# A change to a kernel

A Trainium2 kernel in Tile. Each change is traced through the code before it is run; then its result is given, and at the end why.

## The inputs

From the reference program:

~~~python
D_MODEL = 1024
BATCH = 1
SEQ = 2048
DEPTH = 1
D_INNER = D_MODEL
HEAD_DIM = 64
N_HEADS = D_INNER // HEAD_DIM
N_MIXERS = 2
GRID_W = 64
NA_ROWS = 8
NA_COLS = 16
NA_QBLOCK = 16
NA_KBLOCK = NA_QBLOCK + NA_COLS
DIL_PAIRS = ((128, 1), (512, 4), (2048, 16))
N_DIL_GROUPS = len(DIL_PAIRS)
RMS_EPS = 1e-6
NEG_INF = -1e30
kernel_name = "hybrid_natten_dilated_encoder"
_drawn_inputs = setup_inputs
def setup_inputs(seed: int = 0) -> dict:
    key = jax.random.key(seed)
    ks = jax.random.split(key, 10)
    f32 = jnp.float32
    n_in_a = 4 * D_INNER
    n_in_b = (3 * N_DIL_GROUPS + 1) * D_INNER
    return {
        "x": jax.random.normal(ks[0], (BATCH, SEQ, D_MODEL), f32),
        "norm_0": 1.0 + 0.02 * jax.random.normal(ks[1], (D_MODEL,), f32),
        "w_in_0": jax.random.normal(ks[2], (D_MODEL, n_in_a), f32) * D_MODEL ** -0.5,
        "rpb_0": 0.02 * jax.random.normal(ks[3], (N_HEADS, 2 * NA_ROWS - 1, 2 * NA_COLS - 1), f32),
        "w_out_0": jax.random.normal(ks[4], (D_INNER, D_MODEL), f32) * D_INNER ** -0.5,
        "norm_1": 1.0 + 0.02 * jax.random.normal(ks[5], (D_MODEL,), f32),
        "w_in_1": jax.random.normal(ks[6], (D_MODEL, n_in_b), f32) * D_MODEL ** -0.5,
        "w_out_1": jax.random.normal(ks[7], (D_INNER, D_MODEL), f32) * D_INNER ** -0.5,
        "norm_f": 1.0 + 0.02 * jax.random.normal(ks[8], (D_MODEL,), f32),
    }
def setup_inputs(seed=0):
    import zlib
    import numpy as np
    out = dict(_drawn_inputs(seed))
    spreads = {}
    factors = {'norm_0': 8.0, 'rpb_0': 24.106, 'norm_f': 8.985}
    for name, (base, spread) in spreads.items():
        noise = np.random.default_rng([zlib.crc32(name.encode()), seed]).standard_normal(out[name].shape)
        drawn = base * np.exp(spread * noise) if base else spread * noise
        out[name] = __import__('jax').numpy.asarray(drawn.astype(out[name].dtype))
    for name, factor in factors.items():
        out[name] = (out[name] * factor).astype(out[name].dtype)
    return out
~~~

## The kernel

This version passes the check below. Parts that the changes do not touch are left out, as marked.

~~~python
from contextlib import ExitStack
import numpy as np
import concourse.bass as bass
import concourse.tile as tile
from concourse import mybir
from concourse._compat import with_exitstack
from concourse.masks import make_identity
F32 = mybir.dt.float32
F32R = mybir.dt.float32r
BF16 = mybir.dt.bfloat16
I32 = mybir.dt.int32
AF = mybir.ActivationFunctionType
OP = mybir.AluOpType
PSUM = bass.MemoryType.PSUM
DRAM = bass.MemoryType.DRAM
S, D, H, HD = 2048, 1024, 16, 64
ROWS, GW, KH, KW = 32, 64, 8, 16
NK = D // 128
NU = 4 * D // 256
NP = H // 2
# ... lines 21 to 26 left out
KEY_ROWS = [(0, 11), (4, 19), (12, 27), (20, 32)]
KEY_COLS = [(0, 24), (8, 40), (24, 56), (40, 64)]
ROW_TYPE = [0, 1, 1, 2]
# ... lines 30 to 33 left out
MASK_ALL = sum(sum(n) for n in MASK_N[:2])
LAST_ALL = sum(MASK_N[2])
KINDS = {"q": 0, "k": 4, "v": 8, "g": 12}
def mask_table():
    out = []
    for t, (u0, u1) in enumerate(TYPE_ROWS):
        T = (0, 1, 3)[t]
        for c, (v0, v1) in enumerate(TYPE_COLS):
            C = (0, 1, 3)[c]
            half, qr, col, strip, kr, kc = np.ogrid[:2, T * 8:T * 8 + 8, :8, :(v1 - v0) // 8, T * 8 + u0:T * 8 + u1, :8]
            qc = C * 16 + half * 8 + col
            kc = C * 16 + v0 + strip * 8 + kc
            rs = np.clip(qr - KH // 2, 0, ROWS - KH)
            cs = np.clip(qc - KW // 2, 0, GW - KW)
            ok = (kr >= rs) & (kr < rs + KH) & (kc >= cs) & (kc < cs + KW)
            out.append(np.where(ok, 0.0, NEG).astype(np.float32).reshape(128, -1))
    return np.concatenate(out, axis=1)
def strips(C):
    out = []
    for s in range(KEY_COLS[C][0] // 8, KEY_COLS[C][1] // 8):
        halves = [h for h in range(2) if abs(2 * C + h - s) <= 1]
        out.append((s, s - KEY_COLS[C][0] // 8, halves[0] * 64, len(halves) * 64))
    return out
@with_exitstack
def build(ctx, tc, x, xr, xt, wg, rpb, last, w_out, n0, nf, masks, out):
# ... lines 59 to 63 left out
    k_lo = [dram.tile([128, S], F32, name=f"k_lo{p}") for p in range(NP)]
    sgd = [dram.tile([128, S], F32, name=f"sgd{p}") for p in range(NP)]
    vd = [dram.tile([4, S, 128], F32, name=f"vd{u}") for u in range(2)]
    ogd = [dram.tile([128, 4, NP, 128], F32, name=f"ogd{T}") for T in range(4)]
    def pool(name, bufs):
        p = ctx.enter_context(tc.tile_pool(name=name, bufs=bufs))
        return lambda shape, dt, nm: p.tile(shape, dt, name=nm, tag=name)
    one = ctx.enter_context(tc.tile_pool(name="one", bufs=1))
    xs = pool("xs", 32)
# ... lines 73 to 79 stand in the diff
        if not vhalf:
            t = vp([128, 1024], dt, nm)
            vhalf.extend((t[:, :512], t[:, 512:]))
        return vhalf.pop(0)
# ... lines 84 to 92 stand in the diff
    tiny = ctx.enter_context(tc.tile_pool(name="tiny", bufs=6))
    banks = ctx.enter_context(tc.tile_pool(name="banks", bufs=8, space=PSUM))
    def bank(n, name):
        return banks.tile([128, n], F32, name=name, tag="bank")
    ident = one.tile([128, 128], F32, name="ident")
    make_identity(nc, ident)
    ones = one.tile([128, 128], F32, name="ones")
    nc.vector.memset(ones, 1.0)
    onesr = one.tile([128, 128], F32R, name="onesr")
# ... lines 102 to 104 left out
    accs = [one.tile([128, 512], F32, name=f"acc{i}") for i in range(2)]
    nc.sync.dma_start(g0, n0)
    def rsqrt(y, m, n):
        h = tiny.tile([128, 8], I32, name="h")[:, :n]
        a = tiny.tile([128, 8], F32, name="a")[:, :n]
        nc.vector.tensor_scalar(h, m.bitcast(I32), 1, None, op0=OP.arith_shift_right)
        nc.vector.tensor_scalar(y.bitcast(I32), h, -1, 0x5F3759DF, op0=OP.mult, op1=OP.add)
        for _ in range(3):
            nc.vector.tensor_tensor(a, y, y, OP.mult)
            nc.vector.scalar_tensor_tensor(a, a, -0.5, m, op0=OP.mult, op1=OP.mult)
            nc.vector.scalar_tensor_tensor(y, a, 1.5, y, op0=OP.add, op1=OP.mult)
    MK = []
    def load_masks():
        MK.append(mkp([128, MASK_ALL], BF16, "mk"))
# ... lines 119 to 123 left out
    def load_item(it):
# ... lines 125 to 129 left out
        elif kind == "w":
# ... lines 131 to 133 left out
    def use_item(it):
        kind, a, b = it
        state["event"] = clock[0]
        t = raws.pop(it)
# ... lines 138 to 140 left out
        elif kind == "w":
            u, ph = a
            if KINDS["v"] <= u < KINDS["g"]:
                t = t.rearrange("p (k c) -> p k c", c=256)
                a = u // 2 * 2, ph
# ... lines 146 to 148 left out
                s = slice(u % 2 * 256, u % 2 * 256 + 256)
# ... lines 150 to 153 left out
            nc.scalar.activation(h, t, AF.Copy)
            nc.vector.tensor_tensor(l, t, h.bitcast(F32), OP.subtract)
        else:
            h, l = xs([128, 512], F32R, "woh"), xs([128, 512], F32R, "wol")
            woh[a, b], wol[a, b] = h, l
            nc.scalar.activation(h, t, AF.Copy)
            nc.vector.tensor_tensor(l, t, h.bitcast(F32), OP.subtract)
    rows = {}
    def square(t, half, tile_):
        c = t // 4
        if c not in rows:
            rows[c] = tiny.tile([128, 8], F32, name="ss")
        i = 2 * (t % 4) + half
        nc.scalar.activation(tile_, tile_, AF.Square, accum_out=rows[c][:, i:i + 1])
    def stats(c):
        ss = rows.pop(c)
        m = tiny.tile([128, 8], F32, name="m")[:, :4]
        nc.vector.tensor_tensor(m, ss[:, 0:8:2], ss[:, 1:8:2], OP.add)
        nc.vector.tensor_scalar(m, m, 1.0 / D, EPS, op0=OP.mult, op1=OP.add)
        rsqrt(rt[:, 4 * c:4 * c + 4], m, 4)
    dgs = {}
    def diagonal(c):
        dg = ev([128, 512], F32, "dg")
        for i in range(4):
            nc.vector.tensor_scalar(dg[:, i * 128:(i + 1) * 128], ident, rt[:, 4 * c + i:4 * c + i + 1], None,
# ... lines 179 to 199 left out
    units_two = [(k, j) for j in range(2) for k in "kqg"]
# ... lines 201 to 203 left out
    for n, (k, j, ph, c) in enumerate(halves):
# ... lines 205 to 209 left out
    for n, (k, j, ph, c) in enumerate(halves):
# ... lines 211 to 237 left out
    quiet = [False]
    def consume(n, asked=False):
        for _ in range(n):
# ... lines 241 to 281 left out
    def give(kind, hp, c, t, bank_=False):
        while sum(e[1][0] in "kqg" for e in later) > 1:
# ... lines 284 to 286 left out
        to, at = (lambda o: lay(kind, o), of(kind, t)) if bank_ else (lambda o: o, t)
# ... lines 288 to 325 left out
        nc.scalar.activation(v, p, AF.Copy, scale=rt[:, t:t + 1] if t < 8 else 1.0)
# ... lines 327 to 333 left out
    def seven_products(us, c0, X1, also):
        seq = [(n, P) for n in range(len(us)) for P in order7]
        last = len(us) - 1
# ... lines 337 to 353 left out
        def product(n, P):
            if P in (1, 6, 5):
                B[n, P] = bank(512, "pp")
                for Q in {1: (2,), 6: (7, 4), 5: (3,)}[P]:
                    B[n, Q] = B[n, P]
            x, t = X1[uses[P][1]], F.pop((n, P))
            for k in range(4):
                c = slice(k * 128, k * 128 + 128)
                for m in range(3):
                    nc.tensor.matmul(B[n, P], t[:, int(m == 2), c], x[k][int(m == 1)],
                                     start=P in (1, 6, 5) and k == 0 and m == 0, stop=k == 3 and m == 2,
                                     skip_group_check=True)
                    due(1)
# ... lines 367 to 370 left out
        def add(n, i, P):
# ... lines 372 to 381 left out
        def ahead(i, lead=6):
            n, j = divmod(i, 7)
            if j == 5 and n + 2 <= last:
                for f in ("A21", "A22", "A11"):
                    load_w(n + 2, f)
            if j == 0 and n + 1 <= last:
# ... lines 388 to 392 left out
            if f and n + 1 <= last:
                sum_(n + 1, f)
        def run():
            then = []
            for i, (n, P) in enumerate(seq):
                product(n, P)
# ... lines 399 to 402 left out
                elif P == 6:
                    add(n, "2", 6)
                elif P == 2:
                    if c0 == 0:
                        evac(kind, 2 * j, c0, B[n, 2], then)
                    else:
                        then.append(lambda kind=kind, j=j, p=B[n, 2]: give(kind, 2 * j, c0, p, True))
                elif P == 7:
                    add(n, "3", 7)
                elif P == 5:
                    out_(n, 1, c0 + 1, 5, U[n, "3"], then)
                elif P == 4:
                    out_(n, 1, c0, 4, U[n, 1], then)
                elif P == 3:
# ... lines 417 to 420 left out
                also(n - last, i - 7 * n)
# ... lines 422 to 427 left out
    def load_x(c0, f, k, to):
        r, c = int(f[1]) - 1, int(f[2]) - 1 + c0
        nc.sync.dma_start(to, xt[(4 * r + k) * 128:(4 * r + k + 1) * 128, c * 512:(c + 1) * 512])
    def normed(f, c, k, t):
        nc.vector.scalar_tensor_tensor(t, t, gain(f, k), rb[c], op0=OP.mult, op1=OP.mult)
    def split_to(h, l, t, scale):
        if scale is None:
            nc.scalar.activation(h, t, AF.Copy)
            nc.vector.tensor_tensor(l, t, h.bitcast(F32), OP.subtract)
        else:
            nc.scalar.activation(h, t, AF.Copy, scale=scale)
            nc.vector.scalar_tensor_tensor(l, t, scale, h.bitcast(F32), op0=OP.mult, op1=OP.subtract)
    VR, W = {}, {}
    def load_v0(u, a, b, t=None, cols=slice(0, 512)):
        key = u, a, b
        if key not in VR:
            VR[key] = t or raw([128, 512], F32, "raw")
        o = 512 * b
        nc.sync.dma_start(VR[key][:, cols], wg[KINDS["v"] + 2 * u + a, :, o + cols.start:o + cols.stop])
    def split_v(u, a, b, ks=(0, 1)):
# ... lines 448 to 450 left out
        s, k = slice(a * 256, a * 256 + 256), slice(ks[0], ks[-1] + 1)
        h, l = W[u, b][0][:, k, s], W[u, b][1][:, k, s]
        nc.scalar.activation(h, t[:, k], AF.Copy)
        nc.vector.tensor_tensor(l, t[:, k], h.bitcast(F32), OP.subtract)
        if (a, ks[-1]) == (1, 1):
            for a in range(2):
                del VR[u, a, b]
    ps = {}
    def values_of(X1, u, ts, ks):
        for t in ts:
            if ks[0] == 0:
                ps[t] = bank(512, "pv")
        for k in ks:
            x = X1["B%d%d" % (k // 4 + 1, ts[0] // 4 % 2 + 1)][k % 4]
            h, l = W[u, k // 2][0][:, k % 2], W[u, k // 2][1][:, k % 2]
            for m, (a, b) in enumerate(((x[0], h), (x[0], l), (x[1], h))):
                for t in ts:
# ... lines 468 to 473 stand in the diff
    def stage_one():
        us = [("k", j) for j in range(4)] + [(k, j) for j in range(4) for k in "qg"]
        X1 = {f: [(xs([128, 512], F32R, "h"), xs([128, 512], F32R, "l")) for _ in range(4)]
# ... lines 477 to 493 stand in the diff
            for t, j in hs:
                rows_in[t, j] = mp([128, 512], F32, "row")
                nc.sync.dma_start(rows_in[t, j], xr[t * 128:t * 128 + 128, 512 * j:512 * j + 512])
        def square_rows(*hs):
            for t, j in hs:
                square(t, j, rows_in.pop((t, j)))
        def also(n, i):
            m = n + len(us) - 1
            if (m, i) == (4, 0):
                reorder_rstd(0)
                reorder_rstd(1)
            if m < 8 and i == 2:
                more_rows[m] = xp([128, 512], F32, "row"), xp([128, 512], F32, "row")
                for j in range(2):
                    nc.sync.dma_start(more_rows[m][j], xr[(8 + m) * 128:(9 + m) * 128, 512 * j:512 * j + 512])
            if m < 8 and i == 6:
                for j, t in enumerate(more_rows.pop(m)):
# ... lines 511 to 517 left out
            if (n, i) == (-3, 5):
                spot2 = mkp([128, 3, 512], F32, "spot")
                L2["x11"] = [spot2[:, k] for k in range(3)] + [lp([128, 512], F32, "land")]
                for k in range(4):
                    load_x(2, "x11", k, L2["x11"][k])
            if (n, i) == (-2, 2):
                L2["x21"] = [xp([128, 512], F32, "land") for _ in range(4)]
# ... lines 525 to 531 left out
            if n == 0:
                if i == 0:
                    for a, b in ((0, 0), (1, 0), (0, 1)):
                        load_v0(0, a, b)
                    X2["B11"] = [(xs([128, 512], F32R, "h"), xs([128, 512], F32R, "l")) for _ in range(4)]
                    for k in (0, 1):
                        split_to(*X2["B11"][k], L2["x11"][k], None)
                elif i == 1:
                    for a, b in ((1, 1), (0, 2), (1, 2)):
                        load_v0(0, a, b)
                    for k in (2, 3):
                        split_to(*X2["B11"][k], L2["x11"][k], None)
                    split_v(0, 0, 0)
                    split_v(0, 1, 0)
                elif i == 2:
                    X2["B21"] = [(xs([128, 512], F32R, "h"), xs([128, 512], F32R, "l")) for _ in range(4)]
                    split_v(0, 0, 1)
                elif i == 3:
                    split_v(0, 1, 1)
                    L2["x12"] = [vh([128, 512], F32, "land") for _ in range(4)]
                    for k in range(4):
                        load_x(2, "x12", k, L2["x12"][k])
                    for a in range(2):
                        load_v0(0, a, 3)
                elif i in (4, 5):
# ... lines 557 to 561 left out
        norms = {(-2, 3): ("x11", 0), (-2, 5): ("x11", 1), (-1, 0): ("x11", 2), (-1, 1): ("x11", 3),
                 (-1, 3): ("x21", 0), (-1, 4): ("x21", 1), (-1, 5): ("x21", 2), (-1, 6): ("x21", 3)}
        ahead, run = seven_products(us, 0, X1, also)
        load_v0(0, 0, 0, cols=slice(0, 256))
        load_v0(0, 1, 0, cols=slice(0, 256))
        load("x11", 0)
        load_v0(0, 0, 0, cols=slice(256, 512))
        load_v0(0, 1, 0, cols=slice(256, 512))
        load("x11", 1)
# ... lines 571 to 575 left out
        for k in range(4):
            load("x12", k)
# ... lines 578 to 581 left out
        for k in range(NK):
# ... lines 583 to 585 left out
            elif k == 1:
                split_v(0, 0, 0, (1,))
                split_v(0, 1, 0, (1,))
            elif k % 2 == 0:
# ... lines 590 to 592 left out
            split("B" + f[1:], land[f][k % 4], k % 4, f)
            values_of(X1, 0, (0, 1, 2, 3), (k,))
        for k in range(4):
            split("B12", land["x12"][k], k, "x12")
# ... lines 597 to 600 left out
        values_of(X1, 0, (4, 5), range(4))
        for k in range(4):
            split("B22", land["x22"][k], k, "x22")
        square_rows(*halves_of(0)[6:])
        load_rows(*halves_of(1)[:4])
        values_of(X1, 0, (4, 5), range(4, 8))
# ... lines 607 to 613 left out
        for b in range(4):
            values_of(X1, 0, (6, 7), (2 * b, 2 * b + 1))
# ... lines 616 to 625 left out
        for k in range(4):
            y = ev([128, 512], F32, "y")
            a, b, c = land["x11"][k], land["x12"][k], land["x22"][k]
            nc.scalar.activation(y, b, AF.Copy, scale=gain("x12", k))
            nc.vector.tensor_tensor(b, b, a, OP.subtract)
            nc.vector.scalar_tensor_tensor(c, c, gain("x22", k), y, op0=OP.mult, op1=OP.subtract)
            nc.vector.scalar_tensor_tensor(a, a, gain("x11", k), c, op0=OP.mult, op1=OP.add)
        for t in (6, 7):
            evac_v(0, t, ps[t])
        def tile_v(t, *do):
            values_of(X1, 1, (t,), range(NK))
            for f in do:
                f()
        def t4():
            for k in range(4):
                d = land["x21"][k]
                nc.vector.scalar_tensor_tensor(d, d, gain("x21", k), land["x11"][k], op0=OP.mult, op1=OP.subtract)
        def some(f, x, *ks):
            return lambda: [split(f, land[x][k], k) for k in ks]
        def slot(*is_):
            return lambda: [ahead(i, -1) for i in is_]
        def t1(*ks):
            return lambda: [split("T1", land["x12"][k], k, "x11") for k in ks]
        v = lambda t: lambda: evac_v(1, t, ps[t])
        tile_v(4, some("T2", "x11", 0, 1, 2, 3))
        tile_v(5, v(4), t4, slot(-9), some("T3", "x22", 0, 1))
        tile_v(6, v(5), some("T3", "x22", 2, 3), slot(-8, -7))
        tile_v(7, v(6), lambda: diagonal(0), some("T4", "x21", 0), slot(-6))
        tile_v(0, v(7), lambda: spread_rstd(0), some("T4", "x21", 1), lambda: diagonal(1))
        tile_v(1, v(0), lambda: spread_rstd(1), t1(0, 1, 2))
        tile_v(2, v(1), t1(3), some("T4", "x21", 2, 3))
        values_of(X1, 1, (3,), (0, 1))
        v(2)()
        ahead(-5)
        values_of(X1, 1, (3,), (2, 3))
        ahead(-4)
        ahead(-3)
        values_of(X1, 1, (3,), (4, 5))
        ahead(-2)
        values_of(X1, 1, (3,), (6, 7))
        ahead(-1)
        v(3)()
# ... lines 668 to 679 stand in the diff
                    load_ahead()
                    load_e(0, xp)[0]()
                elif i == 1:
                    load_e(0, xp)[1]()
                    load_masks()
                if i in (1, 2, 3, 4):
                    consume(1)
                if i == 5:
                    consume(2)
                if i in (4, 5):
                    bias(0, 0, i - 4)
                if i == 3:
                    for f in load_k(0, 0) + [load_q(0, 0)]:
                        f()
                if i == 5:
                    split_q(0, 0)
        ahead, run = seven_products(units_two, 2, X2, also)
        def pair(u, ts, *do):
            for b in range(4):
                values_of(X2, u, ts, (2 * b, 2 * b + 1))
# ... lines 700 to 703 left out
        def block(f, x, *ks):
            def g():
                if f not in X2:
                    X2[f] = [(xs([128, 512], F32R, "h"), xs([128, 512], F32R, "l")) for _ in range(4)]
# ... lines 708 to 715 left out
        def v(u, *ts):
            return lambda: [evac_v(u, t, ps[t]) for t in ts]
        def t123(*ks):
            def g():
                for k in ks:
                    a, b, c = x11[k], x12[k], x22[k]
                    nc.vector.tensor_tensor(c, c, b, OP.subtract)
                    nc.vector.tensor_tensor(b, b, a, OP.subtract)
                    nc.vector.tensor_tensor(a, a, c, OP.add)
            return g
        def t4(*ks):
            def g():
                for k in ks:
                    nc.vector.tensor_tensor(x21[k], x21[k], x11[k], OP.subtract)
            return g
# ... lines 731 to 737 stand in the diff
        def t1(*ks):
            def g():
                for k in ks:
                    split_to(*X2["B12"][k], x12[k], None)
                X2["T1"] = X2["B12"]
            return g
        pair(0, (8, 9), both(w(0, 3), lambda: spread_rstd(3)), both(lw(1, 0), block("B12", x12, 0, 1)), block("B12", x12, 2, 3),
             block("B22", x22, 0, 1))
        pair(0, (10, 11), both(v(0, 8, 9), block("B22", x22, 2, 3)), t123(0), t123(1), lw(1, 1))
        pair(0, (12, 13), v(0, 10, 11), t123(2), t123(3), both(t4(0, 1, 2, 3), lw(1, 2)))
        pair(0, (14, 15), both(v(0, 12, 13), w(1, 0)), both(w(1, 1), lw(1, 3)), w(1, 2), w(1, 3))
        pair(1, (12,), v(0, 14, 15), form("T2", x11, 0), form("T2", x11, 1))
        pair(1, (13,), both(v(1, 12), form("T2", x11, 2)), form("T2", x11, 3))
        pair(1, (14,), both(v(1, 13), form("T3", x22, 0)), form("T3", x22, 1))
        pair(1, (15,), both(v(1, 14), lambda: ahead(-9, -1)), form("T3", x22, 2), form("T3", x22, 3))
        pair(1, (8,), both(v(1, 15), lambda: ahead(-8, -1)), t1(0), t1(1), lambda: ahead(-7, -1))
        pair(1, (9,), both(v(1, 8), t1(2)), t1(3), lambda: ahead(-6, -1), form("T4", x21, 0))
        pair(1, (10,), both(v(1, 9), form("T4", x21, 1)), form("T4", x21, 2), form("T4", x21, 3))
# ... lines 756 to 763 left out
    def projections():
        for n, (kind, j, ph, c) in enumerate(halves):
            state["half"] = n
            w = (KINDS[kind] + j, ph)
# ... lines 768 to 783 left out
    KT, VT, QT, EM, SG, E = {}, {}, {}, {}, {}, {}
    LAST, stored_at = {}, {}
    order = [(p, 0) for p in range(NP)] + [(p, T) for p in range(NP) for T in (1, 2)] + [(p, 3) for p in range(NP)]
    pairs = [(p, T, (h, h + 1)) for p, T in order for h in (0, 2)]
    N = len(pairs)
    lastp = {T: p for p, T in order}
    def slot(T, p):
        return 7 if p == lastp[T] else p - (p > lastp[T])
    def width(C):
        return KEY_COLS[C][1] - KEY_COLS[C][0]
    def load_k(p, T):
        r0, r1 = KEY_ROWS[T]
        n = (r1 - r0) * GW
        must(*[("k", p, c) for c in range(r0 // 8, (r1 + 7) // 8)])
        KT[p, T] = []
        def keys(src):
            t = kp([128, 960], F32R, "kt")
            KT[p, T].append(t.rearrange("p (r c) -> p r c", c=GW))
            nc.sync.dma_start(t[:, :n].bitcast(F32), src[p][:, r0 * GW:r1 * GW])
        return [lambda: keys(k_hi), lambda: keys(k_lo)]
    def load_q(p, T):
        must(("q", p, T))
        def queries():
            QT[p, T] = t = lp([128, 512], F32, "qr")
            nc.sync.dma_start(t, qd[p][:, T * 512:T * 512 + 512])
        return queries
    def split_q(p, T):
        t = QT[p, T]
        QT[p, T] = h, l = qp([128, 512], F32R, "qh"), qp([128, 512], F32R, "ql")
        split_to(h, l, t, HD ** -0.5)
    def load_v(p, T):
        r0, r1 = KEY_ROWS[T]
        must(*[("v", p // 4, t) for t in range(r0 // 2, (r1 + 1) // 2)])
        rows = vd[p // 4][p % 4].rearrange("(k s) d -> k s d", s=8)[8 * r0:8 * r1]
        VT[p, T] = t = vp([128, 1024], F32, "vt").rearrange("p (s d) -> p s d", s=8)
        nc.sync.dma_start(t[:8 * (r1 - r0)], rows)
    def load_sg(p, T):
        must(("g", p, T))
        SG[p, T] = sp([128, 512], F32, "sgt")
        nc.sync.dma_start(SG[p, T], sgd[p][:, T * 512:T * 512 + 512])
    def load_e(p, pool_=None):
        def rows(s):
            t = (pool_ or ep)([128, 512], F32, "e")[:, :480]
            E[p, s] = t.rearrange("p (u v) -> p u v", v=32)
            nc.sync.dma_start(t, rpb[2 * p + s])
        return [lambda: rows(0), lambda: rows(1)]
    def bias(p, ty, cty):
        m0 = sum(sum(n) for n in MASK_N[:ty]) + sum(MASK_N[ty][:cty])
        (u0, u1), (v0, v1) = TYPE_ROWS[ty], TYPE_COLS[cty]
        n = MASK_N[ty][cty]
        sh = lambda a: a.rearrange("p (s u v) -> p s u v", u=u1 - u0, v=8)
        for s in range(2):
            t = mp([128, 512], F32, "em")[:, :n]
            EM[p, ty, cty, s] = t
            (nc.gpsimd if attending[0] or not s else nc.vector).tensor_tensor(
                sh(t), E[p, s][:, u0 + 4:u1 + 4, v0 + 8:v1 + 8].rearrange("p u (s v) -> p s u v", v=8), sh(MK[0][:, m0:m0 + n]), OP.add)
    def load_last(p):
# ... lines 841 to 848 stand in the diff
            for s in range(2):
                EM[p, 2, cty, s] = t = ts.pop(0)[:, :n]
                fs.append(lambda t=t, a=at, n=n, s=s: nc.sync.dma_start(t, last[2 * p + s, :, a:a + n]))
# ... lines 852 to 858 stand in the diff
        r0, r1 = KEY_ROWS[T]
        got = []
        for C in cs:
            c0, c1 = KEY_COLS[C]
            qs = slice(C * 128, C * 128 + 128)
            pst = [bank((r1 - r0) * (c1 - c0), f"s{s}") for s in range(2)]
            for m, (qq, kk) in enumerate(((qh, kh), (qh, kl), (ql, kh))):
                for s in range(2):
# ... lines 867 to 932 stand in the diff
            nc.vector.tensor_tensor(og, o, SG.pop((p, T)), OP.mult)
            def keep():
                nc.sync.dma_start(ogd[T][:, :, slot(T, p)], og.rearrange("p (i q) -> p i q", i=4))
                written.add(("og", p, T))
                stored_at[p, T] = clock[0]
            def direct():
                t = lp([128, 512], F32R, "last")
                LAST[T] = h, l = t[:, :256], t[:, 256:]
                nc.scalar.activation(h, og[:, :256], AF.Copy)
                nc.vector.tensor_tensor(l, og[:, :256], h.bitcast(F32), OP.subtract)
            if T == 3 and p == lastp[T]:
                store(("last", T), 2, direct)
            store(("og", p, T), 4, keep)
    late = {}
    def late_loads():
        for j in range(2):
            nc.sync.dma_start(accs[j], bass.AP(tensor=nf.tensor, offset=nf.offset + 512 * j,
                                               ap=[[0, 128], [1, 512]]))
            store(("nf", j), 40, lambda j=j: nc.scalar.activation(accs[j], accs[j], AF.Copy, scale=-float(D) ** 0.5 * 2 * ROOT[0] * 0.375 * ROOT_K ** 2))
        late["nf"] = accs
    RES, G, Y = {}, {}, {}
    tiles = S // 128
    def parts(n):
        T, i = divmod(n, 4)
        return NK - 1 if T == 3 and i < 2 else NK
    def og_ready(n):
        T = n // 4
# ... lines 960 to 964 left out
        T, i = divmod(n, 4)
# ... lines 966 to 971 left out
    def split_og(n):
# ... lines 973 to 975 left out
        for j in range(2):
            s = slice(4 * j, min(4 * j + 4, parts(n)))
            nc.scalar.activation(h[:, s], t[:, s], AF.Copy)
            nc.vector.tensor_tensor(l[:, s], t[:, s], h[:, s].bitcast(F32), OP.subtract)
        G[n] = [(h[:, i], l[:, i]) for i in range(parts(n))]
        if parts(n) < NK:
            q = slice(n % 4 * 128, n % 4 * 128 + 128)
            G[n].append((LAST[n // 4][0][:, q], LAST[n // 4][1][:, q]))
    squared = [0]
    def add_rows(n, j, ps):
        xr = RES.pop((n, j))
        state["event"] = clock[0]
        if j == 0:
            Y[n] = [], tiny.tile([128, 8], F32, name="st3")
        y, st = (raw if j else ev)([128, 512], F32, "y"), Y[n][1]
        Y[n][0].append(y)
        if n == tiles - 1:
            cut = [slice(0, 256), slice(256, 512)] if j else [slice(0, 512)]
            for s in cut:
                nc.vector.tensor_tensor(y[:, s], ps[:, s], xr[:, s], OP.add)
            for k, s in enumerate(cut):
                to = st[:, (j if k == 0 else 5):(j if k == 0 else 5) + 1]
                nc.scalar.activation(xr[:, s], y[:, s], AF.Square, scale=0.5 ** 0.5, accum_out=to)
            w = (raw if j else ev)([128, 512], F32, "yw")
            nc.vector.tensor_tensor(w, y, late["nf"][j], OP.mult)
            Y[n][0][j] = w
            if j == 0:
                nc.vector.tensor_scalar(st[:, 6:7], st[:, 0:1], 0.5 * D * EPS, None, op0=OP.add)
            else:
                nc.vector.tensor_scalar(st[:, 7:8], st[:, 1:2], st[:, 6:7], None, op0=OP.add)
            squared[0] += 1
            return
        nc.vector.tensor_tensor(y, ps, xr, OP.add)
        def square():
            nc.scalar.activation(xr, y, AF.Square, scale=0.5 ** 0.5, accum_out=st[:, j:j + 1])
            squared[0] += 1
        store(("y", n, j), 5, square)
    def finish(n):
        y, st = Y[n]
        h, r, a = st[:, 2:3], st[:, 3:4], st[:, 4:5]
        def root():
            if n == tiles - 1:
                nc.vector.tensor_scalar(h, st[:, 5:6], st[:, 7:8], None, op0=OP.add)
# ... lines 1019 to 1023 left out
            nc.vector.scalar_tensor_tensor(r, a, 0.5 * ROOT[1], r, op0=OP.subtract, op1=OP.mult)
            nc.vector.scalar_tensor_tensor(a, r, h, r, op0=OP.mult, op1=OP.mult)
            nc.vector.scalar_tensor_tensor(a, a, 10 / (3 * ROOT_K), a, op0=OP.subtract, op1=OP.mult)
            nc.vector.scalar_tensor_tensor(r, a, 5 / ROOT_K ** 2, r, op0=OP.add, op1=OP.mult)
        def scale():
            if n == tiles - 1:
                nc.scalar.activation(y[0], y[0], AF.Copy, scale=r)
                nc.vector.tensor_scalar(y[1], y[1], r, None, op0=OP.mult)
            else:
                for j in range(2):
                    nc.vector.scalar_tensor_tensor(y[j], y[j], r, late["nf"][j], op0=OP.mult, op1=OP.mult)
# ... lines 1035 to 1038 left out
        if ended[0]:
            store(("y", n), 12, root)
            store(("y", n), 24, scale)
            store(("y", n), 44, send)
        else:
            roots.append((clock[0] + 8, n, root, scale, send))
    roots = []
    ended = [False]
    def run_roots():
        while roots and (roots[0][0] <= clock[0] or ended[0]):
            _, n, root, scale, send = roots.pop(0)
            root()
            store(("y", n), 9, scale)
            store(("y", n), 27, send)
    turns_ = [(0, 0), (1, 0), (2, 0), (0, 1), (1, 1), (2, 1)] + [(n, j) for n in range(3, tiles) for j in range(2)]
    place = {}
    for k, (n, j) in enumerate(turns_):
        place.setdefault(n, k)
    ready = dict(loaded=2, split=1, res=RES_EARLY)
    def outputs():
# ... lines 1059 to 1062 left out
        def ahead(k, i=0):
# ... lines 1064 to 1070 left out
            n = ready["split"]
            near = 2 if quiet[0] else -1
            if n < ready["loaded"] and place[n] <= k + near and clock[0] - loaded_at[n] >= 28 and whole(n):
                split_og(n)
                ready["split"] += 1
        for k, (n, j) in enumerate(turns_):
# ... lines 1077 to 1080 left out
            while n >= ready["split"]:
                while not whole(ready["split"]):
                    yield None
                split_og(ready["split"])
                ready["split"] += 1
            p = bank(512, "po")
# ... lines 1087 to 1100 left out
                ahead(k, i)
            while k >= ready["res"]:
                more_rows()
            add_rows(n, j, p)
            if j == 1:
                del G[n]
                finish(n)
    z = ev([128, 512], BF16, "z")
    nc.gpsimd.memset(z, 0.0)
# ... lines 1110 to 1122 stand in the diff
    alive = [True]
    def feed(n, calm=0):
        credit[0] += n
        while credit[0] > 0 or credit[0] > -calm_debt and clock[0] - state["event"] < calm:
            if alive[0]:
                got = next(fill, None)
                if got is None:
                    alive[0] = False
                    continue
            else:
                got = next(outs, None)
                if got is None:
                    due(max(credit[0], 0.0))
                    credit[0] = min(credit[0], 0.0)
                    return
            credit[0] -= got
            due(got)
    def later_loads(fs, lag, step):
        for k, f in enumerate(fs):
            store(("load",), lag + k * step, f)
# ... lines 1143 to 1200 stand in the diff
        due(1)
    due(1e9)
def kernel(**inputs):
    import concourse.bacc as _bacc
    import ml_dtypes
    from concourse.bass_utils import run_bass_kernel_spmd as _run
    x = np.asarray(inputs["x"]).reshape(S, D)
    xp = x.reshape(4, 8, 8, 8, D).transpose(0, 2, 1, 3, 4).reshape(S, D)
    xc = x.reshape(ROWS, 8, 8, D).transpose(0, 2, 1, 3).reshape(S, D)
# ... lines 1210 to 1216 left out
    last, at = [], MASK_ALL
    for (v0, v1), n in zip(TYPE_COLS, MASK_N[2]):
        t = spread.reshape(H, 128, 15, 32)[:, :, u0 + 4:u1 + 4, v0 + 8:v1 + 8]
        t = t.reshape(H, 128, u1 - u0, (v1 - v0) // 8, 8).transpose(0, 1, 3, 2, 4).reshape(H, 128, n)
        last.append(np.where(masks[:, at:at + n] == 0, t, np.float32(NEG)))
        at += n
# ... lines 1223 to 1225 left out
    arrays = {
        "x": np.ascontiguousarray(xp),
# ... lines 1228 to 1231 left out
        "last": np.ascontiguousarray(np.concatenate(last, axis=2)),
# ... lines 1233 to 1238 left out
    args = [nc.dram_tensor(f"in_{n}_dram", a.shape, mybir.dt.from_np(a.dtype), kind="ExternalInput").ap()
            for n, a in arrays.items()]
    args.append(nc.dram_tensor("out_0_dram", (S, D), F32, kind="ExternalOutput").ap())
# ... lines 1242 to 1246 left out
~~~

## The check

Each version is built for the chip and then run in the instruction-level simulator with its race detector on. The run must end, and the outputs must be finite and agree with the reference within bounds. A version can fail by a data race, a semaphore race, a deadlock, NaN or inf, wrong values, a read of memory that it has not written, or a refusal by the build. The simulator fills memory that was never written with NaN and refuses most reads of bytes that still belong to an earlier tile. Tile gives a tile its slot at its first write; tiles of one tag take their slots in the order in which the code first writes them, while other ready work may be reordered; a deadlock over slots is found when the kernel is built.

## Change 1, to the kernel above

~~~diff
--- before.py
+++ after.py
@@ -73,7 +73,7 @@
     wp = pool("wp", 8)
     raw = pool("raw", 6)
     kp = pool("kp", 4)
-    qp = pool("qp", 4)
+    qp = pool("qp", 2)
     vp = pool("vp", 2)
     vhalf = []
     def vh(shape, dt, nm):
@@ -84,9 +84,12 @@
     sp = pool("sp", 2)
     xp = pool("xp", 8)
     mkp = pool("mkp", 1)
-    pa = pool("pa", 2)
+    pt = pool("pt", 1)
     mp = pool("mp", 6)
-    ep = pool("ep", 4)
+    ep = pool("ep", 2)
+    def sixths():
+        t = pt([128, 3072], F32R, "sixths")
+        return [t[:, i * 512:i * 512 + 512] for i in range(6)]
     lp = pool("lp", 1)
     ev = pool("ev", 8)
     rbp = pool("rbp", 3)
@@ -468,6 +471,8 @@
                     o = slice(t % 4 * 128, t % 4 * 128 + 128)
                     nc.tensor.matmul(ps[t], a[:, o], b, start=k == 0 and m == 0, stop=k == NK - 1 and m == 2)
                     due(1)
+    def place_of(slot_):
+        return slot_[0]([128, slot_[1]], F32R, "t")[:, :512] if isinstance(slot_, tuple) else slot_
     X2 = {}
     L2 = {}
     more_rows = {}
@@ -477,17 +482,18 @@
               for f in ("B12", "B11", "B21", "B22")}
         spot = mkp([128, 3, 512], F32, "spot")
         land = {f: [p([128, n], F32, "land")[:, :512] for _ in range(4)]
-                for f, p, n in (("x12", kp, 960), ("x22", qp, 512), ("x11", vh, 512))}
+                for f, p, n in (("x12", kp, 960), ("x22", xp, 512), ("x11", vh, 512))}
+        sixth = sixths()
         land["x21"] = [spot[:, k] for k in range(3)] + [lp([128, 512], F32, "land")]
-        slots = [(mp, 512)] * 6 + [(ep, 512)] * 2 + [(sp, 512)] * 2 + [(pa, 768)] * 2 + [(vh, 512)] * 4
-        slots += [(qp, 512)] * 4 + [(kp, 960)] * 4
+        slots = [(mp, 512)] * 6 + [(qp, 512)] * 2 + [(sp, 512)] * 2 + sixth[:2] + [(vh, 512)] * 4
+        slots += sixth[2:] + [(kp, 960)] * 4
         def load(f, k):
             load_x(0, f, k, land[f][k])
         def split(f, t, k, scale=None):
             if f == "T1":
                 X1.setdefault(f, []).append((xs([128, 512], F32R, "h"), xs([128, 512], F32R, "l")))
             elif f[0] == "T":
-                X1.setdefault(f, []).append(tuple(p([128, n], F32R, "t")[:, :512] for p, n in (slots.pop(0), slots.pop(0))))
+                X1.setdefault(f, []).append((place_of(slots.pop(0)), place_of(slots.pop(0))))
             split_to(*X1[f][k], t, scale and gain(scale, k))
         rows_in = {}
         def load_rows(*hs):
@@ -668,12 +674,13 @@
         run()
     def stage_two():
         x12, x11, x21 = L2["x12"], L2["x11"], L2["x21"]
-        x22 = [qp([128, 512], F32, "land") for _ in range(4)]
+        x22 = [xp([128, 512], F32, "land") for _ in range(4)]
+        sixth = sixths()
         for k in range(4):
             load_x(2, "x22", k, x22[k])
         slots = {"T2": [(mp, 512)] * 4 + [(kp, 960)] * 4,
-                 "T3": [(sp, 512)] * 2 + [(pa, 768)] * 2 + [(qp, 512)] * 3 + [(lp, 512)],
-                 "T4": [(vh, 512)] * 4 + [(mp, 512)] * 2 + [(ep, 512)] * 2}
+                 "T3": [(sp, 512)] * 2 + sixth[:5] + [(lp, 512)],
+                 "T4": [(vh, 512)] * 4 + [(mp, 512)] * 2 + [sixth[5], (qp, 512)]}
         def also(n, i):
             if n == 0:
                 if i == 0:
@@ -731,7 +738,7 @@
         def form(f, x, *ks):
             def g():
                 for k in ks:
-                    h, l = (p([128, n], F32R, "t")[:, :512] for p, n in slots[f][2 * k:2 * k + 2])
+                    h, l = (place_of(a) for a in slots[f][2 * k:2 * k + 2])
                     X2.setdefault(f, []).append((h, l))
                     split_to(h, l, x[k], None)
             return g
@@ -841,8 +848,9 @@
         if p % 2:
             ts = [mp([128, 512], F32, "em") for _ in range(6)]
         else:
-            m = mkp([128, 3, 512], F32, "em")
-            ts = [ep([128, 512], F32, "em") for _ in range(4)] + [m[:, 0], m[:, 1]]
+            m = mkp([128, 1536], F32, "em")
+            e = [ep([128, 512], F32, "em") for _ in range(2)]
+            ts = [m[:, :288], m[:, 288:576], m[:, 576:960], m[:, 960:1344], e[0], e[1]]
         fs = []
         at = 0
         for cty, n in enumerate(MASK_N[2]):
@@ -852,7 +860,7 @@
             at += n
         return fs
     X, PT, O, ST = {}, {}, {}, {}
-    def scores(i):
+    def scores(i, between=None):
         p, T, cs = pairs[i]
         kh, kl = KT[p, T]
         qh, ql = QT[p, T]
@@ -867,66 +875,100 @@
                     a = slice(s * 64, s * 64 + 64)
                     nc.tensor.matmul(pst[s], qq[a, qs], kk[a, :r1 - r0, c0:c1].rearrange("p r (s c) -> p s r c", c=8), start=(m == 0), stop=(m == 2))
             got.append((C, pst))
-        for C, pst in got:
+        ST[i] = st = tiny.tile([128, 12], F32, name="st")
+        for j, (C, pst) in enumerate(got):
             n = (r1 - r0) * width(C)
-            ST[i, C] = st = tiny.tile([128, 6], F32, name="st")
             X[i, C] = [xp([128, 512], F32, f"x{s}")[:, :n] for s in range(2)]
             for s in range(2):
+                o = 2 * j + s
                 nc.vector.tensor_tensor_reduce(X[i, C][s], pst[s], EM[p, ROW_TYPE[T], COL_TYPE[C], s], -1.0, 1e38,
-                                               OP.add, OP.min, st[:, s:s + 1])
+                                               OP.add, OP.min, st[:, o:o + 1])
+            if between and j == 0:
+                between()
             for s in range(2):
-                nc.scalar.activation(X[i, C][s], X[i, C][s], AF.Exp, bias=st[:, s:s + 1], scale=-1.0,
-                                     accum_out=st[:, 2 + s:3 + s])
+                o = 2 * j + s
+                nc.scalar.activation(X[i, C][s], X[i, C][s], AF.Exp, bias=st[:, o:o + 1], scale=-1.0,
+                                     accum_out=st[:, 4 + o:5 + o])
     def normalise(i):
-        for C in pairs[i][2]:
-            st = ST.pop((i, C))
-            nc.vector.reciprocal(st[:, 4:6], st[:, 2:4])
+        st = ST.pop(i)
+        nc.vector.reciprocal(st[:, 8:12], st[:, 4:8])
+        for j, C in enumerate(pairs[i][2]):
             for s in range(2):
-                nc.gpsimd.tensor_scalar(X[i, C][s], X[i, C][s], st[:, 4 + s:5 + s], 0.5, op0=OP.mult, op1=OP.mult)
+                o = 8 + 2 * j + s
+                nc.gpsimd.tensor_scalar(X[i, C][s], X[i, C][s], st[:, o:o + 1], 0.5, op0=OP.mult, op1=OP.mult)
     def split(C):
         return [b for b in strips(C) if b[3] == 128], [b for b in strips(C) if b[3] == 64]
-    def turns(i):
-        p, T, cs = pairs[i]
-        k = 8 * (KEY_ROWS[T][1] - KEY_ROWS[T][0])
-        for C in cs:
+    def places(m):
+        p, T = order[m]
+        put, at = {}, [1024, 1024]
+        for C in range(4):
             full, part = split(C)
-            halves_ = [full + [b for b in part if b[2] == 64 * h] for h in range(2)]
-            t = PT[i, C] = pa([128, 768], F32, "pta")
-            slots = t.rearrange("p (n h q) -> p h n q", h=2, q=64)
-            ph = [bank(384, f"ph{h}") for h in range(2)]
-            for j in range(3):
+            for b, blk in enumerate(full):
                 for s in range(2):
                     for h in range(2):
-                        if j < len(halves_[h]):
-                            o, at, q = j * 128 + s * 64, halves_[h][j][1] * k, slice(64 * h, 64 * h + 64)
-                            nc.tensor.transpose(ph[h][:k, o:o + 64], X[i, C][s][q, at:at + k], ident[q, q])
+                        put[C, blk[0], s, h] = C * 256 + b * 128 + s * 64
+            for blk in part:
+                for s in range(2):
+                    h = blk[2] // 64
+                    put[C, blk[0], s, h] = at[h]
+                    at[h] += 64
+        return put
+    def turns(m):
+        p, T = order[m]
+        k = 8 * (KEY_ROWS[T][1] - KEY_ROWS[T][0])
+        put = places(m)
+        PT[m] = t = pt([128, 3072], F32, "pta").rearrange("p (h c) -> p h c", h=2)
+        banks_ = {}
+        def copy(b):
+            w = (512, 512, 384)[b]
             for h in range(2):
-                n = len(halves_[h])
-                put = (lambda o, i_: nc.scalar.activation(o, i_, AF.Copy)) if h else nc.vector.tensor_copy
-                put(slots[:k, h, :2 * n], ph[h][:k, :128 * n].rearrange("p (n q) -> p n q", q=64))
+                (nc.vector.tensor_copy if h else lambda o, i_: nc.scalar.activation(o, i_, AF.Copy))(
+                    t[:k, h, b * 512:b * 512 + w], banks_[b, h][:k, :w])
+        for b in range(2):
+            for h in range(2):
+                banks_[b, h] = bank(512, f"ph{h}")
+            if b == 0:
+                banks_[2, 0], banks_[2, 1] = bank(384, "ph0"), bank(384, "ph1")
+            lists = [[], []]
+            for C in (2 * b, 2 * b + 1):
+                full, part = split(C)
+                for blks in (full, part):
+                    for blk in blks:
+                        for s in range(2):
+                            for h in range(2):
+                                if (C, blk[0], s, h) in put:
+                                    lists[h].append((put[C, blk[0], s, h], C, s, blk[1] * k))
+            for h in range(2):
+                lists[h].sort()
+            for n in range(max(len(l) for l in lists)):
+                for h in range(2):
+                    if n < len(lists[h]):
+                        o, C, s, at = lists[h][n]
+                        q = slice(64 * h, 64 * h + 64)
+                        nc.tensor.transpose(banks_[o // 512, h][:k, o % 512:o % 512 + 64], X[2 * m + b, C][s][q, at:at + k], ident[q, q])
+                if n == 7:
+                    copy(b)
+        copy(2)
     def values(i):
         p, T, cs = pairs[i]
         k = 8 * (KEY_ROWS[T][1] - KEY_ROWS[T][0])
+        put = places(i // 2)
         if cs[0] == 0:
             O[p, T] = bank(512, "o")
         o = O[p, T]
         vt = VT[p, T]
+        t = PT[i // 2]
         for C in cs:
             X.pop((i, C))
-        def product(C, s, blk, t, at, first, last):
-            strip, _, q0, nq = blk
-            nc.tensor.matmul(o[s * 64:s * 64 + 64, C * 128 + q0:C * 128 + q0 + nq],
-                             vt[:k, strip, s * 64:s * 64 + 64], t[:k, at:at + nq],
-                             start=first, stop=last, skip_group_check=True)
-        for C in cs:
             full, part = split(C)
-            for b, blk in enumerate(full):
+            for b, (strip, _, q0, nq) in enumerate(full + part):
                 for s in range(2):
-                    product(C, s, blk, PT[i, C], b * 256 + s * 128, b == 0, False)
-            for h, blk in enumerate(part):
-                for s in range(2):
-                    product(C, s, blk, PT[i, C], 512 + s * 128 + blk[2], False, h == len(part) - 1)
-            del PT[i, C]
+                    h = slice(q0 // 64, (q0 + nq) // 64)
+                    at = put[C, strip, s, h.start]
+                    to = o[s * 64:s * 64 + 64, C * 128 + q0:C * 128 + q0 + nq]
+                    nc.tensor.matmul(to.rearrange("d (h q) -> d h q", q=64) if nq > 64 else to,
+                                     vt[:k, strip, s * 64:s * 64 + 64], t[:k, h, at:at + 64] if nq > 64 else t[:k, h.start, at:at + 64],
+                                     start=b == 0, stop=b == len(full + part) - 1, skip_group_check=True)
         if cs[1] == 3:
             del VT[p, T]
             og = ev([128, 512], F32, "og")
@@ -1110,13 +1152,13 @@
     zp = bank(512, "zp")
     for _ in range(21):
         nc.tensor.matmul(zp, z[:, :128], z, start=True, stop=True)
-    early = 96 * (12 - len(units_two)) + 192
-    first = 8
-    kept = 60
-    amount = [(early - kept - 3 * first) / 48] * 48 + [(384 + kept - 30) / 18] * 18
-    calm_debt = amount[0] / 2
-    for i in range(3):
-        amount[i] += first
+    cycles = len(order)
+    dense, end_of_it = 28.0, 24
+    amount = [dense] * 25
+    amount[0] += 8
+    amount[1] += 16
+    calm_debt = dense / 4
+    amount += [(96 * (12 - len(units_two)) + 546 - sum(amount) - end_of_it) / (cycles - 25)] * (cycles - 25) + [end_of_it]
     fill = projections()
     outs = outputs()
     credit = [0.0]
@@ -1143,58 +1185,67 @@
     def all_loads():
         while any(e[1][0] == "load" for e in later):
             later.pop(0)[2]()
-    def begin(i):
+    def next_sums(m):
+        return next((n for n in range(m + 1, cycles) if order[n][1] < 2), None)
+    def begin(m):
         all_loads()
-        m = i // 2
         quiet[0] = True
-        if i % 2 == 0 and i < N:
-            p, T = order[m]
-            load_v(p, T)
-            ty = ROW_TYPE[T]
+        if m >= 1:
+            later_loads([lambda: load_sg(*order[m - 1])], 1, 0)
+        if m < cycles:
+            later_loads([lambda: load_v(*order[m])], 4, 0)
+        if m + 1 < cycles:
+            nx = order[m + 1]
+            if nx[1] == 3:
+                later_loads(load_last(nx[0]), 12, 1.5)
+            later_loads(load_k(*nx), 14 if nx[1] < 3 else 22, 5)
+        if m == 0:
+            bias(0, 0, 2)
+            later_loads(load_e(order[1][0]), 5, 3)
+    def middle(m):
+        if 1 <= m < cycles:
+            split_q(*order[m])
+        if m + 1 < cycles:
+            later_loads([load_q(*order[m + 1])], 1, 0)
+    def tables(m):
+        p, T = order[m]
+        ty = ROW_TYPE[T]
+        if (p, ty, 0, 0) not in EM:
             for cty in range(3):
-                if (p, ty, cty, 0) not in EM:
-                    bias(p, ty, cty)
-                    quiet[0] = i == 0
-            if m + 1 < len(order):
-                nx = order[m + 1]
-                kh, kl = load_k(*nx)
-                if nx[1] == 3:
-                    later_loads(load_last(nx[0]), 1, 1.5)
-                elif nx[0] != p:
-                    later_loads(load_e(nx[0]), 5, 3)
-                later_loads([kh, kl], 9, 4)
-        if i % 2 == 0 and 2 <= i <= N:
-            p, T = order[m - 1]
-            later_loads([lambda: load_sg(p, T)], 15, 0)
-    def middle(i):
-        m = i // 2
-        if i % 2 and m + 1 < len(order):
-            split_q(*order[m + 1])
-        if i == 0 or i % 2 and m + 2 < len(order):
-            later_loads([load_q(*order[m + (2 if i else 1)])], 1, 0)
+                bias(p, ty, cty)
+            quiet[0] = False
     stage_one()
     stage_two()
     attending[0] = True
-    for i in range(N + 2):
-        a = amount[i]
-        begin(i)
-        feed(a * 0.25)
-        if quiet[0]:
-            run_roots()
+    for m in range(cycles + 1):
+        a = amount[m]
+        begin(m)
+        feed(a * 0.15)
+        run_roots()
+        feed(a * 0.15)
+        middle(m)
+        feed(a * 0.15)
+        if m:
+            normalise(2 * m - 1)
         feed(a * 0.2)
-        middle(i)
-        feed(a * 0.55, 8)
-        if 0 < i <= N:
-            normalise(i - 1)
-        if i > 1:
-            turns(i - 2)
-        if i == N + 1:
+        if m < cycles:
+            tables(m)
+        feed(a * 0.35, 8)
+        if m:
+            turns(m - 1)
+        if m == cycles:
             all_loads()
             feed(6)
-        if i < N:
-            scores(i)
-        if i > 1:
-            values(i - 2)
+        else:
+            scores(2 * m)
+            scores(2 * m + 1, lambda: normalise(2 * m))
+        if m:
+            values(2 * m - 2)
+            values(2 * m - 1)
+        n = next_sums(m)
+        if 0 < m and n and order[m][1] < 2:
+            for f in load_e(order[n][0]):
+                f()
     ended[0] = True
     store(("roots",), 8, run_roots)
     while next(outs, 0) != 0:
~~~

### Trace

1. The hunks, in order.
- Pools: `qp` 4→2, `ep` 4→2, `pa` (2×768) replaced by `pt` (1×3072); `sixths()` cuts one F32R `pt` tile into six 512-column views.
- `place_of` returns a new pool tile or a ready view.
- `stage_one`: `x22` lands in `xp`; slots use `qp`×2 and the sixths.
- `stage_two`: `x22` in `xp`; T3 and T4 use the sixths and one `qp`.
- `load_last`, even p: four views of one `mkp` [128,1536] tile, two `ep` tiles.
- `scores`/`normalise`: one `st` [128,12] per pair; `between` hook.
- `places`/`turns`/`values`: one `pt` tile per cycle, six banks.
- Main loop: per cycle m; `begin`, `middle`, `tables`, `next_sums` new.

2. SBUF. `qp` frees 4096 B, `ep` 4096 B, `pa` 6144 B; `pt` takes 12288 B. `st` grows from 24 to 48 B over six slots. The net change is a fall of about 2 KB.

3. `stage_one` slots: 6+2+2+2+4+4+4 = 24, for T2, T3, T4 × 4 × 2. T2 takes `mp`×6 and `qp`×2; T3 takes `sp`×2, sixth 0-1, `vh`×4; T4 takes sixth 2-5 and `kp`×4. Each sixth is written once by `split_to`. `x22` holds four `xp` slots until `some("T3", "x22", 2, 3)`; rows there load through `mp`, and `more_rows` starts in `run()`, so `xp` has room.

4. Does `xp` (8) overflow in `stage_two`? `L2["x21"]` holds four slots and `x22` four more: exactly 8. The last `more_rows` pair (m=7) is popped at i == 6, long before. `load_e(0, xp)` at n == 0 needs two slots; `x22` is last read by `form("T3", x22, 3)` and `x21` by `form("T4", x21, 3)`, both before `run()`. The second `sixths()` is first written in `form("T3", x22, 1)`, after the stage-one products that read the first. Both fit.

5. `qp` (2) at the end of `stage_two`. T4 k=3 low part holds one slot; `split_q(0, 0)` at i == 5 needs two. So `ql` waits on the last matmul that reads T4. `order7` and `uses` are left out. The branch order in `run` (6, 2, 7, 5, 4, 3 after the first) puts P=4 at i=5, whose product is issued before `also`. Before the change three `qp` slots held T3 with four needed in sum 5 > 4, so `ql` then waited on T3; `lp` holds T3 while `load_q(0, 0)` runs at i == 3. If T4 is read by P=3 at i=6, that product's matmuls do not need `ql`, but VectorE work traced behind the `ql` subtract could matter. This stays a small risk.

6. `places`. C=0: strips 0,1 full, strip 2 half 1. C=1: strips 2,3 full, 1 half 0, 4 half 1. C=2: 4,5 full, 3 and 6 parts. C=3: strip 5 half 0, 6,7 full. Each half gets three parts, 1024..1407, which is 384 columns and matches `w = 384`. Full places cover C·256 + 0..255, so b=0 fills 0..511 and b=1 512..1023.

7. `turns`. After the sort, entries 0..7 of each list are the eight full blocks, so `copy(b)` at `n == 7` follows both halves' writes. b=0: half 0 has parts at 1024, 1088; half 1 at 1024..1216. b=1: half 0 at 1152..1344; half 1 at 1280, 1344. Bank 2 is wholly written before `copy(2)`. Each half (row tile `q`) has its own bank, which keeps the two row tiles out of one bank, as the Trainium skill, "TensorE: Matmul & The Clock Gate", and its PSUM rule require of tiled writes. `X[2 * m + b, C]` is the pair holding C. In `t`, h stride is 1536 and 1024+384 ≤ 1536.

8. `values`. A full block reads `t[:k, 0:2, at:at+64]` into `to` viewed (h q): column order h, q as before. A part reads half `q0 // 64`. `start=b == 0` for C+1 clears the bank's bits only after C's group ends; parts add onto columns set by the full blocks. The flags equal the old ones.

9. PSUM count. `turns` has at most six banks, released by the copies, which need the `pt` slot: `PT[m-1]` was read by `values` in the cycle before. `scores` takes 4+4, `o` one more, all freed by earlier-traced readers.

10. `xp` in attention. Each pair holds four X. In cycle m, `turns(m - 1)` reads pairs 2m-2, 2m-1 before `scores(2m)`, `scores(2m+1)` take eight. At m=0 the two `E[0]` tiles in `xp` are last read by `bias(0, 0, 2)` in `begin(0)`. No cycle here.

11. `st`: mins in 0..3, sums 4..7, reciprocals 8..11. `normalise(2m)` runs inside `scores(2m+1)` after `scores(2m)` wrote all four sums; `normalise(2m-1)` runs in the next cycle before `turns(m-1)`. At m = 32 it handles pair 63.

12. Q, K, V, gates. `split_q(order[m])` reuses the two `qp` slots after `scores` of m-1; its raw tile came from `middle(m-1)`, flushed by `all_loads`. `kp` holds m and m+1: four. `load_v(order[m])` needs the slot of V[m-2], read in cycle m-1. It is delayed, but first read in cycle m+1 after `all_loads`. `load_sg(order[m-1])` has lag 1 and the feeds of at least 20 units pass it. The lambdas close over `begin`'s own m.

13. E with `ep` = 2. `E[1]` loads in `begin(0)`, used by `tables(1)`. End of m=1 loads p=2, and so on; m=7 gives n=8, p=0. At m=8, (0,1): `tables` builds type 1, then n=9 reloads p=0 needlessly. At m=9 (0,1,0,0) is in `EM`; n=10 loads p=1 into slots whose tiles have no reader and release after their write. m=22 reloads p=7; m=23 has `n` None. Every `bias` reads the right p.

14. `mp` (6) and `load_last`. `begin(23)` calls `load_last(0)`, even: `mkp` and `ep`. `mkp` has one slot, held by masks until `bias` in `tables(22)`; free. Type-2 rows are 20..32, 12 rows: widths 24, 32, 24 give 288, 384, 288, matching views 288, 288, 384, 384 and the `ep` tiles; 1344 ≤ 1536. `begin(24)` loads p=1 into `mp`, whose type-1 tables were last read in cycle 23. `begin(25)` loads p=2 into `mkp`/`ep`, read by cycle 24's `scores`. The `mkp` tile is first written by four DMAs to disjoint columns. `tables` for T=3 finds `EM[p, 2, 0, 0]` set at call time.

15. `tables(m)` takes six `mp` slots held by the previous tables, read by `scores` in cycle m-1. In cycle 0 `EM[0,0,*]` takes six slots after T2/T4 of stage two end; `bias(0,0,0)` and `(0,0,1)` at i = 4, 5 are unchanged.

16. `amount` has 25+7+1 = 33 entries for m = 0..32. Its sum of first part is 724; with `units_two` of 6, (576+546-724-24)/7 ≈ 53, positive. `load_k(*nx)` calls `must` in `begin`; `must`, `store`, `due` and the output stage (lines 241-281, 960-971) are left out, so whether the new pacing meets them cannot be read.

17. Weighing. No certain fault follows from the printed lines. The possible ones are a slot deadlock (step 5, and unseen output-stage use of `xp`, `lp` or `mp` while attention now fills all eight `xp` slots) and pacing against `must`. The riskiest new access is `copy(2)` and the `values` reads of `t`, closed by `w = (512, 512, 384)[b]` matching the three parts per half, with `[:k]` on both sides. The forecast is a pass, with a deadlock at build as the likeliest alternative.

Verdict before the run: it passes the check (chance of passing: 66 in 100).

### Result

The version passed the check.

## Why change 1 passed

A near version failed with a data race:

~~~text
PsumBankConflict: PSUM bank conflict (core 0): PE WRITE(ph1_4869) and the earlier PE WRITE(ph1_4869) both use PSUM bank 2, partitions 0-31, and nothing orders them: the earlier instruction is PE instruction #2442 and engine PE is only synchronized with PE instructions through #2384. PSUM collision: two Tensor Engine matmuls from different row tiles (stationary operands at SBUF partitions 64 and 0, tiling mode 64x128) write the same PSUM bank quadrant (partitions 0-87 and 0-87) without ordering. The PE array runs different row tiles of one tiling mode concurrently; on trn2 this is NRT error 1004 (PSUM_COLLISION) at 4 or more fp32 columns per matmul and silently wrong sums at 1-2 columns.
[cut]
~~~

From that version to this one (the hunks that bear on the fault; 5 others are left out):

~~~diff
--- before.py
+++ after.py
@@ -906,58 +899,64 @@
     def split(C):
         return [b for b in strips(C) if b[3] == 128], [b for b in strips(C) if b[3] == 64]
-    def places(i):
-        cs = pairs[i][2]
-        put = {}
-        at = 1024
-        for j, C in enumerate(cs):
+    def places(m):
+        p, T = order[m]
+        put, at = {}, [1024, 1024]
+        for C in range(4):
             full, part = split(C)
             for b, blk in enumerate(full):
                 for s in range(2):
-                    put[C, blk[0], s] = j * 512 + b * 256 + s * 128
+                    for h in range(2):
+                        put[C, blk[0], s, h] = C * 256 + b * 128 + s * 64
             for blk in part:
                 for s in range(2):
-                    put[C, blk[0], s] = at
-                    at += 64
-        return put, at
-    def turns(i, odd):
-        p, T, cs = pairs[i]
+                    h = blk[2] // 64
+                    put[C, blk[0], s, h] = at[h]
+                    at[h] += 64
+        return put
+    def turns(m):
+        p, T = order[m]
         k = 8 * (KEY_ROWS[T][1] - KEY_ROWS[T][0])
-        put, end_ = places(i)
-        PT[i] = t = pt([128, 1536], F32, "pta")
-        ph = [bank(512, f"ph{h}") for h in range(3)]
-        todo = [[], []]
-        for C in cs:
-            full, part = split(C)
-            for s in range(2):
-                for blk in full:
-                    for h in range(2):
-                        todo[h].append((put[C, blk[0], s] + 64 * h, C, s, blk[1] * k))
-                for blk in part:
-                    todo[blk[2] // 64].append((put[C, blk[0], s], C, s, blk[1] * k))
-        long_ = int(len(todo[1]) > len(todo[0]))
-        for h in range(2):
-            todo[h].sort(key=lambda e: (e[0] // 512 - (h == long_)) % 3)
-        for n in range(len(todo[long_])):
+        put = places(m)
+        PT[m] = t = pt([128, 3072], F32, "pta").rearrange("p (h c) -> p h c", h=2)
+        banks_ = {}
+        def copy(b):
+            w = (512, 512, 384)[b]
             for h in range(2):
-                if n < len(todo[h]):
-                    o, C, s, at = todo[h][n]
-                    q = slice(64 * h, 64 * h + 64)
-                    nc.tensor.transpose(ph[o // 512][:k, o % 512:o % 512 + 64], X[i, C][s][q, at:at + k], ident[q, q])
-        for n, b in enumerate((1, 2, 0)):
-            w = min(512, end_ - b * 512)
-            o, i_ = t[:k, b * 512:b * 512 + w], ph[b][:k, :w]
-            if n % 2 == odd:
-                nc.scalar.activation(o, i_, AF.Copy)
-            else:
-                nc.vector.tensor_copy(o, i_)
+                (nc.vector.tensor_copy if h else lambda o, i_: nc.scalar.activation(o, i_, AF.Copy))(
+                    t[:k, h, b * 512:b * 512 + w], banks_[b, h][:k, :w])
+        for b in range(2):
+            for h in range(2):
+                banks_[b, h] = bank(512, f"ph{h}")
+            if b == 0:
+                banks_[2, 0], banks_[2, 1] = bank(384, "ph0"), bank(384, "ph1")
+            lists = [[], []]
+            for C in (2 * b, 2 * b + 1):
+                full, part = split(C)
+                for blks in (full, part):
+                    for blk in blks:
+                        for s in range(2):
+                            for h in range(2):
+                                if (C, blk[0], s, h) in put:
+                                    lists[h].append((put[C, blk[0], s, h], C, s, blk[1] * k))
+            for h in range(2):
+                lists[h].sort()
+            for n in range(max(len(l) for l in lists)):
+                for h in range(2):
+                    if n < len(lists[h]):
+                        o, C, s, at = lists[h][n]
+                        q = slice(64 * h, 64 * h + 64)
+                        nc.tensor.transpose(banks_[o // 512, h][:k, o % 512:o % 512 + 64], X[2 * m + b, C][s][q, at:at + k], ident[q, q])
+                if n == 7:
+                    copy(b)
+        copy(2)
     def values(i):
         p, T, cs = pairs[i]
         k = 8 * (KEY_ROWS[T][1] - KEY_ROWS[T][0])
-        put, _ = places(i)
+        put = places(i // 2)
         if cs[0] == 0:
             O[p, T] = bank(512, "o")
         o = O[p, T]
         vt = VT[p, T]
-        t = PT.pop(i)
+        t = PT[i // 2]
         for C in cs:
             X.pop((i, C))
@@ -965,7 +964,9 @@
             for b, (strip, _, q0, nq) in enumerate(full + part):
                 for s in range(2):
-                    at = put[C, strip, s]
-                    nc.tensor.matmul(o[s * 64:s * 64 + 64, C * 128 + q0:C * 128 + q0 + nq],
-                                     vt[:k, strip, s * 64:s * 64 + 64], t[:k, at:at + nq],
+                    h = slice(q0 // 64, (q0 + nq) // 64)
+                    at = put[C, strip, s, h.start]
+                    to = o[s * 64:s * 64 + 64, C * 128 + q0:C * 128 + q0 + nq]
+                    nc.tensor.matmul(to.rearrange("d (h q) -> d h q", q=64) if nq > 64 else to,
+                                     vt[:k, strip, s * 64:s * 64 + 64], t[:k, h, at:at + 64] if nq > 64 else t[:k, h.start, at:at + 64],
                                      start=b == 0, stop=b == len(full + part) - 1, skip_group_check=True)
         if cs[1] == 3:
~~~

The likeliest break was in `turns`, where transposes of the two query halves alternate on TensorE, with `q = slice(64 * h, 64 * h + 64)` putting the operands at partition 0 or 64. The rule comes from the Trainium skill, "PSUM — Partial Sum Buffer": different row tiles may not access one bank at once, and software must synchronise them. The message states the same rule.

The near version chose the bank by column alone, `ph[o // 512]`, and wrote half h at `put[C, blk[0], s] + 64 * h`, so both halves of a full block landed in one bank. Its `todo[h].sort(...)` only staggered the halves in issue order, which orders nothing between row tiles. The message names `ph1_4869`, operands at partitions 64 and 0, and output partitions 0-87, matching `k = 8 * 11 = 88` for T = 0; the pair is likely two of those transposes into `ph[1]`.

The passing version writes `banks_[o // 512, h]`: six PSUM tiles, each written by one half only. The halves meet in SBUF through `t[:k, h, ...]`, and `values` reads them with `t[:k, h, at:at + 64]`. On a chip: not run.

The trace in hindsight. Step 7 decided it: each half has its own bank. Step 7 names "TensorE: Matmul & The Clock Gate" together with the PSUM rule; the rule on row tiles is written out in the PSUM page.

Step 5's look back at the old pool is worded loosely but holds: three `qp` slots for T3 plus two for `split_q(0, 0)` make five against four, so `ql` had to take a slot that T3 had held.

Step 13 is false in its account of the reloads. `next_sums` and the main loop test `order[n][1] < 2` and `order[m][1] < 2`, which is T and not the row type, so (p, 2) entries are skipped. At m=8 the result is n=10 and p=1 is loaded; at m=9 nothing is loaded; p=7 is loaded at m=20, and at m=22 the result is already None. No needless reload of p=0 or p=7 takes place. The step's conclusion, that every `bias` reads the right p, still holds.

Steps 5 (`order7`, `uses`), 14 (`MASK_N`) and 16 (`must`, `store`, `due`) rested on left-out lines. The pass settles the slot deadlock and pacing doubts of steps 5, 16 and 17 for this build.

To carry over. When a change repacks PE transposes or matmuls whose operands start at partitions 0 and 64, check that the PSUM tile is chosen by the half as well as by the column. Sorting the issue order does not keep two row tiles out of one bank.
